# A change to a kernel

A Trainium2 kernel in raw Bass. Each change is traced through the code before it is run; then its result is given, and at the end why.

## The inputs

From the reference program:

~~~python
D_MODEL = 1024
BATCH = 1
SEQ = 128
DEPTH = 4
DEC_BATCH = 1
DEC_SEQ = 256
PAST_LEN = 128
GRID_W = 64
N_MIXERS = 3
N_ATTN_LAYERS = (DEPTH + 2) // 3
N_POOL_LAYERS = (DEPTH + 1) // 3
N_RET_LAYERS = DEPTH // 3
HEAD_DIM = 128
N_HEADS = D_MODEL // HEAD_DIM
N_KV_HEADS = 2
Q_BLOCK = 128
ROPE_THETA = 10000.0
POOL_WINDOWS = (2, 4, 8, 16)
POOL_GROUP = D_MODEL // 4
RET_HEADS = 8
RET_DK = D_MODEL // RET_HEADS
RET_DV = 2 * RET_DK
RET_CHUNK = 128
N_GROUPS = 4
EXPERTS_PER_GROUP = 4
N_EXPERTS = N_GROUPS * EXPERTS_PER_GROUP
D_EXPERT = 256
TOP_K_IN_GROUP = 2
EPS = 1e-6
kernel_name = 'hybrid_diffusion_trunk_step'
~~~

The reference program's inputs, by name, type and shape:

~~~text
x_prompt: float32 [1, 128, 1024]
x_sample: float32 [1, 256, 1024]
cache_k: float32 [1, 2, 128, 2, 128]
cache_v: float32 [1, 2, 128, 2, 128]
state_ret: float32 [1, 1, 2, 8, 128, 256]
c: float32 [1, 1024]
c_ctx: float32 [1024]
norm1: float32 [4, 1024]
norm2: float32 [4, 1024]
w_ada: float32 [4, 1024, 6144]
b_ada: float32 [4, 6144]
attn_w_qkv: float32 [2, 1024, 1536]
attn_q_norm: float32 [2, 128]
attn_k_norm: float32 [2, 128]
attn_w_o: float32 [2, 1024, 1024]
pool_w: float32 [1, 4, 256, 256]
pool_scale: float32 [1, 1024]
ret_w_in: float32 [1, 1024, 6144]
ret_decay_logit: float32 [1, 2, 8]
ret_norm: float32 [1, 2048]
ret_w_out: float32 [1, 2048, 1024]
moe_w_router_g: float32 [4, 1024, 4]
moe_b_router_g: float32 [4, 4]
moe_w_router_e: float32 [4, 1024, 16]
moe_b_router_e: float32 [4, 16]
moe_w_gate: float32 [4, 16, 1024, 256]
moe_w_up: float32 [4, 16, 1024, 256]
moe_w_down: float32 [4, 16, 256, 1024]
norm_f: float32 [1024]
~~~

## The kernel

This version passes the check below. Parts that the changes do not touch are left out, as marked.

~~~python
from contextlib import ExitStack
import numpy as np
D = 1024
KD = D // 128
SEQ, DEC, PAST = 128, 256, 128
TILES = (SEQ + DEC) // 128
T = TILES * 128
COND = (0, 1, 1)
DEPTH = 4
HEADS, KV, HD = 8, 2, 128
NQKV = (HEADS + 2 * KV) * HD
NQK = HEADS + KV
RH, RK, RV = 8, 128, 256
GROUPS, PER = 4, 4
EXPERTS = GROUPS * PER
FE = 256
CAP = 64
SLOTS = 2 * CAP
# ... lines 19 to 24 left out
EPS = 1e-6
# ... lines 26 to 31 left out
def shape_constants():
    p = np.arange(128, dtype=np.float32)
    ident = np.eye(128, dtype=np.float32)
# ... lines 35 to 50 left out
    scale = np.float32(RK ** -0.5)
# ... lines 52 to 59 left out
    rope = np.stack([np.stack([cos, cos], 2), np.stack([-sin, sin], 2)], 1).reshape(2, 128, 2 * 128)
    rope = np.ascontiguousarray(rope.transpose(1, 0, 2))
# ... lines 62 to 67 left out
def build_trunk(nc, A, O, depth=DEPTH):
    import concourse.bass as bass
    from concourse import mybir
    F, R, I32 = mybir.dt.float32, mybir.dt.float32r, mybir.dt.int32
    ALU, ACT, AX = mybir.AluOpType, mybir.ActivationFunctionType, mybir.AxisListType
    ds = bass.ds
    PE, V, S, G = nc.tensor, nc.vector, nc.scalar, nc.gpsimd
    size = lambda shape: 4 * int(np.prod(shape))
# ... lines 76 to 81 left out
    def keep(name, shape, dt=F):
        return place(name, shape, dt)[0]
# ... lines 84 to 88 left out
    dn_ring = [keep(f"down_weights{i}", [2, D]) for i in range(4)]
    dn2_at = dn_at + 2 * size([2, D])
    gate_bc = keep("gate_bc", [2, D])
    tmp_at = top[0]
    tmp = keep("residual_term", [2, 512])
    mraw = keep("ada_raw", [DEPTH, 48, 2])
    mods = keep("mods", [48, 2])
    kb = keep("const_base", [3 * 128 + 2 + 4 + QUADS - 1 + 64 + STEPS + EXPERTS * EXPERTS + UNITS + 2 * EXPERTS])
    vecs = keep("vector_rows", [3, 128])
    vT = keep("vectors", [96 + 192])
    cond32 = keep("cond_columns", [KD, 32])
    wr = keep("router_weights", [DEPTH, KD, 32])
    rb = keep("router_bias", [DEPTH, 20])
# ... lines 102 to 107 stand in the diff
    unit_ids = keep("unit_experts", [DEPTH, UNITS], I32)
# ... lines 109 to 115 stand in the diff
    def region(*items, start=base):
        out, at = [], start
        for name, shape, *dt in items:
            t, at = place(name, shape, *(dt or [F]), at=at)
# ... lines 120 to 129 stand in the diff
    (oT, qT), _ = region(("oT", [HEADS, T]), ("qT", [HEADS, T]))
    (hp, win_a, win_b, icnt), _ = region(("h_padded", [KD, PW]), ("win_a", [2, PW]), ("win_b", [2, PW]),
                                         ("inv_count", [4, PW]), start=mix0)
    (uT,), dn_end = region(("pool_u", [KD, PW]), start=dn2_at)
    assert dn_end <= dn2_at + 2 * size([2, D])
    (yTo, rMT), dn_end = region(("yT_odd", [RH, T]), ("ret_mask", [RH, 128]), start=dn2_at)
# ... lines 136 to 147 stand in the diff
    assert dn_end <= dn_at + 2 * size([2, D])
    (yTe,), _ = region(("yT_even", [RH, T]))
    (hlo,), _ = region(("h_lo", [TILES, D], R))
# ... lines 151 to 158 stand in the diff
                                   start=mod_at)
    assert hg_end <= mod_at + size([4, D])
    (ofin,), _ = region(("y_final", [TILES, D]), start=mix0)
    y_rows = nc.dram_tensor("y_by_slot", (EXPERTS * CAP + UNITS * SUB, D), F, kind="Internal").ap()
    ident, tri, iota = kb[:, 0:128], kb[:, 128:256], kb[:, 256:384]
# ... lines 164 to 173 left out
    ps = [nc.alloc_psum_tensor(f"bank{i}", [128, 512], F) for i in range(8)]
    sems = {}
    def sem(name):
        if name not in sems:
            sems[name] = nc.alloc_semaphore(name)
        return sems[name]
# ... lines 180 to 223 left out
        CREDIT.update(ret_in_sb=1, ret_gate_sb=1, ret_yT_sb=1, ret_O_ps=1, state_stored=16)
# ... lines 225 to 228 left out
    def atleast(eng, name, n):
        eng.wait_ge(sem(name), n + CREDIT.get(name, 0))
# ... lines 231 to 282 left out
        for half in range(2):
# ... lines 284 to 291 left out
    def _(sp):
# ... lines 293 to 326 left out
        for l in range(depth):
# ... lines 328 to 338 left out
            if l % 3 == 2:
# ... lines 340 to 353 left out
                sp.wait_ge(sem("ret_y"), RH)
# ... lines 355 to 415 left out
            sp.dma_start(dst, ofin[:, t, :]).then_inc(sem("stored"), 16)
        sp.wait_ge(sem("stored"), 16 * TILES)
# ... lines 418 to 429 stand in the diff
            last = PE.matmul(ps[bank][:, q * 128:(q + 1) * 128],
# ... lines 431 to 445 stand in the diff
        for kk in range(2):
            for g in range(4):
# ... lines 448 to 450 left out
    def pe_ada_columns(pe, idx, bank=4):
# ... lines 452 to 482 left out
    def pe_attention(pe, l):
        f, a = first_panel["mix", l], l // 3
        def turn(heads, banks):
            for h in heads:
                b = ps[banks[h % len(banks)]]
                done = NQK * a + h
                if h - heads[0] >= len(banks):
                    pe.wait_ge(sem("qkT_sb"), done + 1 - len(banks))
                for t in range(TILES):
                    last = PE.transpose(b[:, t * 128:(t + 1) * 128], qkv[:, t, h * HD:(h + 1) * HD], ident)
                if h >= HEADS:
                    last = PE.transpose(b[:, 384:512], ckv[:, 0, (h - HEADS) * HD:(h - HEADS + 1) * HD], ident)
                last.then_inc(sem("qkT_ps"), 1)
# ... lines 496 to 499 left out
        pe.wait_ge(sem("hT_dve"), KD // 2 * (2 * l + 1))
        pe.wait_ge(sem("hT_act"), KD // 2 * (2 * l + 1))
        for i in range(3):
            panel_landed(pe, f + i)
            if i == 1 and l:
                pe.wait_ge(sem("gate_bc"), 4 * (2 * l + 1))
            if i == 2:
                pe.wait_ge(sem("qkv_sb"), 9 * a + 3)
            for t in range(TILES):
                pe_project(pe, f + i, t, KD, lambda k, t: hT[:, k, t * 128:(t + 1) * 128], (0, 4, 0)[i] + t)
                if l or i or t:
                    ada_turn(FIRST_ADA + 3 * i + t)
# ... lines 512 to 521 stand in the diff
        turn(range(0, HEADS), (4, 5, 6))
        if l == 0:
# ... lines 524 to 532 stand in the diff
        pe.wait_ge(sem("qk_ready"), 3 * TILES * (a + 1))
        turn(range(HEADS, NQK), (0, 1))
        pe.wait_ge(sem("qkT_sb"), NQK * (a + 1))
        def scores(h):
# ... lines 537 to 539 left out
            PE.matmul(ps[b0][:, 0:128], qT[:, h, 0:128], kT[:, g, 0:128], start=True, stop=True)
            PE.matmul(ps[b0][:, 128:512], qT[:, h, 128:256], kT[:, g, 128:512], start=True, stop=True)
            PE.matmul(ps[b0 + 1][:, 0:384], qT[:, h, 256:384], kT[:, g, 128:512], start=True, stop=True)\
# ... lines 543 to 588 left out
        if l == 0:
            pe_static_columns(pe, STATIC_ADA - 1)
# ... lines 591 to 598 stand in the diff
            for t in range(TILES):
# ... lines 600 to 606 left out
    def pe_retention(pe, l):
        f = first_panel["mix", l]
# ... lines 609 to 616 stand in the diff
                pe.wait_ge(sem(f"ada_landed{2 + j}"), 48 * (STATIC_ADA // 2) + 48 * h)
# ... lines 618 to 646 left out
        def mix(h):
# ... lines 648 to 674 left out
            PE.matmul(ps[5][:, 0:256], rqb[:, 1, :], rs0[:, 1, :], start=False, stop=True).then_inc(sem("ret_O_ps"), 1)
# ... lines 676 to 697 left out
        for half in range(2):
# ... lines 699 to 709 left out
    def pe_route(pe, l):
        n = 2 * l + 1
        pe.wait_ge(sem("hT_dve"), KD // 2 * (n + 1))
        pe.wait_ge(sem("hT_act"), KD // 2 * (n + 1))
        pe.wait_ge(sem("router_pad"), 1)
        pe.wait_ge(sem("router_landed"), 64 * DEPTH)
        for kk in range(2):
            for g in range(4):
# ... lines 718 to 728 stand in the diff
            PE.matmul(ps[2][:, t * 16:(t + 1) * 16], tri, asg[:, t, :], start=True, stop=t == 0)
            for u in range(t):
                PE.matmul(ps[2][:, t * 16:(t + 1) * 16], ones[:], asg[:, u, :], start=False, stop=u == t - 1)
# ... lines 732 to 738 stand in the diff
                last = PE.matmul(ps[half][:], Pm[:, j, t, :], part[:, t, half * 512:half * 512 + 512],
                                 start=t == 0 and n == 0, stop=t == TILES - 1 and n == 1)
        last.then_inc(sem(signal), 1)
    def pe_gathered_T(pe, signal):
        for k in range(KD):
            last = PE.transpose(ps[k // 4][:, (k % 4) * 128:(k % 4) * 128 + 128],
                                hgt[:].rearrange("p (c k) -> p k c", k=KD)[:, k, :], ident)
# ... lines 746 to 765 left out
        pe.wait_ge(sem("row_P"), n + 1)
# ... lines 767 to 801 left out
        for half in range(2):
# ... lines 803 to 821 left out
        for half in range(2):
# ... lines 823 to 833 left out
    def _(pe):
        pe.wait_ge(sem("vec_landed"), 32)
        pe.wait_ge(sem("const_landed"), 16)
        for a in range(3):
            last = PE.transpose(ps[0][:, a * 96:(a + 1) * 96], vecs[0:96, a, :], ident[0:96, 0:96])
# ... lines 839 to 844 left out
        for l in range(depth):
# ... lines 846 to 859 stand in the diff
                pe_row(pe, l, q)
# ... lines 861 to 864 left out
        pe.wait_ge(sem("rstd"), TILES * (2 * depth + 1))
        for half in range(2):
            for q in range(4):
                last = PE.matmul(ps[4 + half][:, q * 128:(q + 1) * 128],
                                 vT[:, 72 + 4 * half + q:73 + 4 * half + q].broadcast_to([128, 128]), ident,
# ... lines 870 to 878 left out
    def _(dve):
        step = Order(dve, "dve_step")
# ... lines 881 to 898 left out
        def ada_mod(l, idx, p, bank=4):
            atleast(dve, "ada_col", idx + 1)
# ... lines 901 to 916 stand in the diff
                    last = V.tensor_scalar(hT_out(l, sub, k, c), src, mod_col(1 + 3 * sub, k, c),
                                           mod_col(3 * sub, k, c), ALU.mult, ALU.add)
                last.then_inc(sem("hT_dve"), 1)
        def residual(l, order):
            b = prj_base[l] + (3 * TILES if l % 3 == 0 else 0)
            dve.wait_ge(sem("gate_bc"), 4 * (2 * l + 1))
            for m in range(2 * TILES):
# ... lines 924 to 929 left out
                V.tensor_tensor(tmp[:, m % 2, :], ps[3 * half + t][:], gate_bc[:, COND[t], half * 512:half * 512 + 512],
                                ALU.mult).then_inc(sem("mix_term"), 1)
        def attention(l):
# ... lines 933 to 937 left out
            for i, (h0, h1) in enumerate(((0, 4), (4, 8), (8, NQK))):
# ... lines 939 to 949 left out
                for t in range(TILES):
# ... lines 951 to 966 left out
                    V.tensor_tensor(qkv[:, t, o], qkv[:, t, o], ropet[:, o], ALU.add).then_inc(sem("qk_ready"), 1)
# ... lines 968 to 971 left out
            def maxima(h):
# ... lines 973 to 978 left out
                V.tensor_scalar(mx[:, 2 + h % 2, :], mx[:, h % 2, :], -float(HD) ** -0.5, None, ALU.mult).then_inc(sem("neg_max"), 1)
# ... lines 980 to 995 left out
        def pool(l):
            dve.wait_ge(sem("pool_pads"), 1)
            dve.wait_ge(sem("hT_dve"), KD // 2 * (2 * l + 1))
            dve.wait_ge(sem("hT_act"), KD // 2 * (2 * l + 1))
            dve.wait_ge(sem("count_landed"), 16)
            for g, win in enumerate(WINDOWS):
# ... lines 1002 to 1012 left out
                V.tensor_tensor(uT[:, 2 * g:2 * g + 2, PAD:PW - PAD], dst[:, :, PAD:PW - PAD],
                                hp[:, 2 * g:2 * g + 2, PAD:PW - PAD], ALU.subtract).then_inc(sem("pool_u"), 1)
                dve.wait_ge(sem("pool_u"), g + 1)
        def decay_tables():
# ... lines 1017 to 1033 left out
            for h in range(RH):
# ... lines 1035 to 1037 left out
                V.tensor_tensor(rMT[:, h, :], rMT[:, h, :], rof[:, h % 2, 0:128], ALU.add).then_inc(sem("mask_done"), 1)
        def retention(l):
            decay_tables()
            dve.wait_ge(sem("mask_exp"), 2 * RH + 1)
            dve.wait_ge(sem("mask_done"), RH)
            with dve.Fori(0, RH) as h:
                step.enter(h, 5)
                dve.wait_ge(sem("ret_qkv"), h + 1)
                V.tensor_copy(rqkv[:, 1, :], ps[1][:]).then_inc(sem("ret_in_sb"), 1)
# ... lines 1047 to 1052 left out
                V.tensor_copy(rqT[:], ps[5][:, 0:T]).then_inc(sem("ret_T_sb"), 1)
# ... lines 1054 to 1082 left out
                V.tensor_tensor(rof[:], rof[:], rg[:], ALU.mult).then_inc(sem("ret_y"), 1)
# ... lines 1084 to 1094 left out
        def route(l):
# ... lines 1096 to 1123 left out
            for t in range(TILES):
                last = V.tensor_tensor(asg[:, t, :].rearrange("p (g e) -> p g e", g=4),
# ... lines 1126 to 1135 stand in the diff
        counted, excl = rt[:, 480:544], rt[:, 544:560]
        def units(l):
# ... lines 1138 to 1148 left out
            step(V.tensor_tensor(excl, incl, nov, ALU.subtract))
# ... lines 1150 to 1158 left out
            step(V.tensor_tensor(uprod, b(excl), numbers, ALU.is_gt))
            step(V.tensor_tensor(ue[:], ue[:], uprod, ALU.subtract))
# ... lines 1161 to 1166 stand in the diff
            step(V.tensor_reduce(rank_u[:, t, :], uprod, AX.X, ALU.add))
            step(V.tensor_tensor(rank_u[:, t, :], rank_u[:, t, :], first, ALU.subtract))
# ... lines 1169 to 1178 left out
        def token_slots(l):
# ... lines 1180 to 1195 left out
            step(last)
            for i, oh in enumerate((oh1, oh2)):
# ... lines 1198 to 1213 stand in the diff
                last = V.tensor_tensor(Pm[:, j, t, :].rearrange("p (s c) -> p s c", s=units_n),
                                       iota[:, 0:width].unsqueeze(1).broadcast_to([128, units_n, width]),
# ... lines 1216 to 1237 left out
        def row(l, q):
# ... lines 1239 to 1244 left out
            V.tensor_tensor(act[:], ps[2][:, FE:2 * FE], silu[:], ALU.mult).then_inc(sem("row_act"), 1)
# ... lines 1246 to 1248 left out
        def more(n, p):
# ... lines 1250 to 1252 left out
            V.tensor_tensor(act[:], ps[2][:, FE:2 * FE], silu[:], ALU.mult).then_inc(sem("o_act"), 1)
        def combine(l):
            for t in range(TILES):
# ... lines 1256 to 1258 left out
                term = V.tensor_tensor(ytok[:, 1, t, :], ytok[:, 1, t, :], gate_bc[:, COND[t], :], ALU.mult)
# ... lines 1260 to 1264 left out
        dve.wait_ge(sem("vT_ps"), 1)
        V.memset(cond32[:], 0.0)
# ... lines 1267 to 1273 stand in the diff
                collect(0, 0, FIRST_ADA)
                finish_mods(0, (0, 1))
# ... lines 1276 to 1281 left out
            elif l % 3 == 1:
                pool(l)
            else:
                retention(l)
            residual(l, step)
# ... lines 1287 to 1296 stand in the diff
            units(l)
            shares(l)
            for q in range(ROWS):
# ... lines 1300 to 1302 left out
                elif q <= TILES:
                    unit_ranks(q - 1)
            more_quads(dve, more, passes, l)
            dve.wait_ge(sem("gate_bc"), 4 * (2 * l + 2))
# ... lines 1307 to 1313 stand in the diff
            for half in range(2):
                o = slice(half * 512, half * 512 + 512)
                last = V.scalar_tensor_tensor(ofin[:, t, o], x[:, t, o], rstd[:, t:t + 1], ps[4 + half][:], ALU.mult, ALU.mult)
            last.then_inc(sem("final_ready"), 1)
    @block.scalar
    def _(act_e):
        e = act_e
        step = Order(e, "act_step")
        def sum_squares(n):
            if n == 0:
                e.wait_ge(sem("x_landed"), 32)
            if n:
                e.wait_ge(sem("msq"), TILES * n)
            for t in range(TILES):
                if n % 2:
# ... lines 1329 to 1348 stand in the diff
                for c, src in enumerate((ps[k % 4][:, 0:128], ps[k % 4][:, 128:T])):
# ... lines 1350 to 1366 stand in the diff
            S.activation(mpan[:], ps[bank][:, 0:ADA_N], ACT.Copy).then_inc(sem("ada_evac"), 1)
        def attention(l):
            a = l // 3
            e.dma_start(ckv[:, 0, :], A["cache_k"][0, a].rearrange("s h d -> s (h d)")).then_inc(sem("cache_landed"), 16)
            e.dma_start(ckv[:, 1, :], A["cache_v"][0, a].rearrange("s h d -> s (h d)")).then_inc(sem("cache_landed"), 16)
            e.dma_start(gqk[:, 0, :], A["attn_q_norm"][a:a + 1, :].broadcast_to([128, HD])).then_inc(sem("attn_landed"), 16)
            e.dma_start(gqk[:, 1, :], A["attn_k_norm"][a:a + 1, :].broadcast_to([128, HD])).then_inc(sem("attn_landed"), 16)
            e.dma_start(rope[:], A["k_rope"]).then_inc(sem("attn_landed"), 32)
            def panel_rows(i):
                for t in range(TILES):
                    e.wait_ge(sem("proj_done"), prj_base[l] + 3 * i + t + 1)
                    S.activation(qkv[:, t, i * 512:(i + 1) * 512], ps[(0, 4, 0)[i] + t][:], ACT.Copy).then_inc(sem("qkv_sb"), 1)
                    if l == 0:
# ... lines 1380 to 1388 stand in the diff
                    e.dma_start(y_rows[SLOTS * (ROWS + p):SLOTS * (ROWS + p + 1), :], tmp[:].rearrange("p a n -> p (a n)"))\
                        .then_inc(sem("zeros_stored"), 16)
# ... lines 1391 to 1398 stand in the diff
                if h < HEADS:
                    S.activation(qT[:, h, :], b[:, 0:T], ACT.Copy).then_inc(sem("qkT_sb"), 1)
                else:
                    S.activation(kT[:, h - HEADS, 0:128], b[:, 0:128], ACT.Copy)
                    S.activation(kT[:, h - HEADS, 128:256], b[:, 384:512], ACT.Copy)
                    S.activation(kT[:, h - HEADS, 256:512], b[:, 128:384], ACT.Copy).then_inc(sem("qkT_sb"), 1)
            e.dma_start(O["new_cache_k"][0, a].rearrange("s h d -> s (h d)"), qkv[:, 0, HEADS * HD:NQK * HD])\
                .then_inc(sem("cache_stored"), 16)
            e.dma_start(O["new_cache_v"][0, a].rearrange("s h d -> s (h d)"), qkv[:, 0, NQK * HD:])\
                .then_inc(sem("cache_stored"), 16)
            def soft(h):
# ... lines 1410 to 1414 left out
                for u, (src, lo, hi) in enumerate(units):
                    S.activation(prob[:, h % 2, lo:hi], src, ACT.Exp, bias=stat[:, 6 + 3 * (h % 2) + u:7 + 3 * (h % 2) + u],
                                 scale=float(HD) ** -0.5, accum_out=stat[:, 12 + 3 * (h % 2) + u:13 + 3 * (h % 2) + u])\
                        .then_inc(sem("prob"), 1)
            def probs_T(h):
# ... lines 1420 to 1423 left out
                S.activation(probT[:, h % 2, 0:512], ps[4][:], ACT.Copy).then_inc(sem("probT_sb"), 1)
                e.wait_ge(sem("probT_ps"), 2 * n + 2)
                S.activation(probT[:, h % 2, 512:896], ps[5][:, 0:384], ACT.Copy).then_inc(sem("probT_sb"), 1)
# ... lines 1427 to 1429 left out
            for h in range(HEADS):
# ... lines 1431 to 1439 left out
                S.activation(oT[:, h, :], ps[6][:, 0:T], ACT.Copy).then_inc(sem("oT_sb"), 1)
                if l == 0:
                    ada_copy(20 + 3 * h, 7)
            if l == 0:
                for idx in range(42, STATIC_ADA):
# ... lines 1445 to 1451 stand in the diff
            e.wait_ge(sem("decay_in"), 1)
            S.activation(rsm[:, 32:48], rsm[:, 16:32], ACT.Exp).then_inc(sem("decay_exp"), 1)
            e.wait_ge(sem("log_decay"), 1)
            lgc = lambda d, h: rsm[:, 96 + 8 * d + h:97 + 8 * d + h]
            for h in range(RH):
                if h >= 2:
                    e.wait_ge(sem("mask_done"), h - 1)
                S.activation(rMT[:, h, :], kret[:, 0:128], ACT.Exp, scale=lgc(0, h)).then_inc(sem("mask_exp"), 1)
                S.activation(rof[:, h % 2, 0:128], kret[:, 256:384], ACT.Exp, scale=lgc(1, h)).then_inc(sem("mask_exp"), 1)
                S.activation(rdf[:, h, :], kret[:, 512:640], ACT.Exp, scale=lgc(0, h))
                S.activation(rdb[:, h, :], kret[:, 640:768], ACT.Exp, scale=lgc(1, h))
            S.activation(rsm[:, 112:120], rsm[:, 96:104], ACT.Exp, scale=kret[:, 768:769])
            S.activation(rsm[:, 120:128], rsm[:, 104:112], ACT.Exp, scale=kret[:, 769:770])
            S.activation(rsm[:, 128:144], rsm[:, 96:112], ACT.Exp, scale=128.0).then_inc(sem("mask_exp"), 1)
            st_in, st_out = A["state_ret"], O["new_state_ret"]
            e.wait_ge(sem("mask_done"), RH)
            with e.Fori(0, RH) as h:
                atleast(e, "ret_O_ps", h)
                e.dma_start(rs0[:], st_in[0, 0, :, ds(h, 1)].rearrange("a o k v -> k (a o) v")).then_inc(sem("state_in"), 16)
                e.wait_ge(sem("ret_qkv"), h + 1)
                for t in (0, 2):
                    S.activation(rqkv[:, t, :], ps[t][:], ACT.Copy).then_inc(sem("ret_in_sb"), 1)
                e.wait_ge(sem("ret_gate"), h + 1)
                S.activation(rg[:, 0:2, :], ps[3][:].rearrange("p (t v) -> p t v", t=2), ACT.Silu)
                S.activation(rg[:, 2, :], ps[4][:, 0:256], ACT.Silu).then_inc(sem("ret_gate_sb"), 1)
                e.wait_ge(sem("ret_T_ps"), h + 1)
                S.activation(rkT[:], ps[6][:, 0:T], ACT.Copy).then_inc(sem("ret_T_sb"), 1)
                e.wait_ge(sem("ret_U_ps"), h + 1)
                atleast(e, "state_stored", 16 * h)
                S.activation(rso[:], ps[5][:].rearrange("p (a v) -> p a v", a=2), ACT.Copy).then_inc(sem("ret_state_out"), 1)
                e.wait_ge(sem("ret_state_out"), h + 1)
                e.dma_start(st_out[0, 0, :, ds(h, 1)].rearrange("a o k v -> k (a o) v"), rso[:]).then_inc(sem("state_stored"), 16)
# ... lines 1484 to 1486 left out
                for c in range(2):
                    e.wait_ge(sem("ret_yT_ps"), 2 * h + c + 1)
                    S.activation((yTe, yTo)[c][:, ds(h, 1), :].rearrange("p o t -> p (o t)"), ps[6 - c][:, 0:T], ACT.Copy)\
                        .then_inc(sem("ret_yT_sb"), 1)
        def route(l):
# ... lines 1492 to 1501 stand in the diff
            n = ROWS * l + q
            e.wait_ge(sem("row_gather"), 2 * n + 1)
            if n:
                e.wait_ge(sem("row_hT"), n)
            S.activation(hgt[:, 0:512], ps[0][:], ACT.Copy).then_inc(sem("row_hgt_act"), 1)
        def row_turned(l, q):
# ... lines 1508 to 1511 left out
            S.activation(hg[:, q % 2, 0:4, :], ps[0][:].rearrange("p (k s) -> p k s", k=4), ACT.Copy).then_inc(sem("row_hg_act"), 1)
        def row(l, q):
# ... lines 1514 to 1517 left out
            S.activation(silu[:], ps[2][:, 0:FE], ACT.Silu).then_inc(sem("row_silu"), 1)
# ... lines 1519 to 1523 left out
            S.activation(actT[:], ps[3][:, 0:256].rearrange("p (c s) -> p c s", c=2), ACT.Copy).then_inc(sem("row_actT_sb"), 1)
            if rows_of(l, q):
                e.wait_ge(sem(f"y_stored{par}"), 16 * rows_of(l, q))
            for half in range(2):
                e.wait_ge(sem("row_down"), 2 * n + half + 1)
                S.activation(ybuf[:, par, half * 512:half * 512 + 512], ps[6 + half][:], ACT.Copy).then_inc(sem("row_y"), 1)
# ... lines 1530 to 1532 left out
            e.dma_start(y_rows[SLOTS * q:SLOTS * q + SLOTS, :], ybuf[:, par, :]).then_inc(sem(f"y_stored{par}"), 16)
        def more(n, p):
            atleast(e, "o_gather", 2 * n + 2)
            S.activation(hgt[:, 0:512], ps[0][:], ACT.Copy)
            S.activation(hgt[:, 512:1024], ps[1][:], ACT.Copy).then_inc(sem("o_hgt"), 1)
            atleast(e, "o_hT", n + 1)
            S.activation(hg[:, 1, 0:4, :], ps[0][:].rearrange("p (k s) -> p k s", k=4), ACT.Copy)
            S.activation(hg[:, 1, 4:8, :], ps[1][:].rearrange("p (k s) -> p k s", k=4), ACT.Copy).then_inc(sem("o_hg"), 1)
            atleast(e, "o_gateup", n + 1)
            S.activation(silu[:], ps[2][:, 0:FE], ACT.Silu).then_inc(sem("o_silu"), 1)
            atleast(e, "o_actT", n + 1)
            S.activation(actT[:], ps[3][:, 0:256].rearrange("p (c s) -> p c s", c=2), ACT.Copy).then_inc(sem("o_actT_sb"), 1)
            atleast(e, "o_down", n + 1)
            S.activation(ybuf[:, 1, 0:512], ps[6][:], ACT.Copy)
            S.activation(ybuf[:, 1, 512:1024], ps[7][:], ACT.Copy).then_inc(sem("o_y"), 1)
            atleast(e, "o_y", n + 1)
            e.dma_start(y_rows[ds(SLOTS * ROWS + SLOTS * p, SLOTS), :], ybuf[:, 1, :]).then_inc(sem("o_stored"), 16)
            atleast(e, "o_stored", 16 * n + 16)
        def scale_rows(l):
            for t in range(TILES):
                e.wait_ge(sem(f"y_gathered{t}"), 32 * (l + 1))
                S.activation(ytok[:, 0, t, :], ytok[:, 0, t, :], ACT.Copy, scale=rt[:, 403 + t:404 + t]).then_inc(sem("y_scaled"), 1)
# ... lines 1555 to 1568 left out
        for l in range(depth):
            norm(l, 0)
            if l:
                gate(2 * l)
            if l % 3 == 0:
# ... lines 1574 to 1582 stand in the diff
            row_gathered(l, 0)
            row_turned(l, 0)
# ... lines 1585 to 1593 left out
    def _(pool):
        for name, c in CREDIT.items():
            pool.sem_inc(sem(name), c)
        def inverse_root(n):
            for t in range(TILES):
                pool.wait_ge(sem("msq"), TILES * n + t + 1)
                G.tensor_tensor(rstd[:, t:t + 1], msq[:, t:t + 1], hpow[:, 0:1], ALU.pow).then_inc(sem("rstd"), 1)
        def combine(l):
# ... lines 1602 to 1609 left out
            for t in range(TILES - 1):
                pool.wait_ge(sem("moe_term"), (TILES - 1) * l + t + 1)
                G.tensor_tensor(x[:, t, :], x[:, t, :], ytok[:, 1, t, :], ALU.add).then_inc(sem(f"moe_added{t}"), 1)
        G.memset(wr[:, :, :, 20:32], 0.0).then_inc(sem("router_pad"), 1)
        G.memset(tmp[:], 0.0).then_inc(sem("zeros"), 1)
        pool.wait_ge(sem("const_landed"), 16)
        for l in range(depth):
# ... lines 1617 to 1623 left out
            elif l % 3 == 1:
                for lo, hi in ((0, POFF[0]), (POFF[0] + SEQ, POFF[1]), (POFF[1] + DEC, PW)):
                    last = G.memset(hp[:, :, lo:hi], 0.0)
                last.then_inc(sem("pool_pads"), 1)
            else:
                with pool.Fori(0, RH) as h:
                    pool.wait_ge(sem("ret_var"), h + 1)
                    G.tensor_tensor(rsm[:, 176:179], rsm[:, 172:175], hpow[:, 0:3], ALU.pow).then_inc(sem("ret_rstd"), 1)
            for m in range(2 * TILES):
                half, t = m // TILES, m % TILES
                o = slice(half * 512, half * 512 + 512)
# ... lines 1635 to 1643 stand in the diff
_INS = ["x_prompt", "x_sample", "cache_k", "cache_v", "state_ret", "w_ada", "b_ada", "attn_w_qkv", "attn_q_norm",
        "attn_k_norm", "attn_w_o", "pool_w", "ret_w_in", "ret_decay_logit", "ret_norm", "ret_w_out",
        "moe_w_router_g", "moe_b_router_g", "moe_w_router_e", "moe_b_router_e", "moe_w_gate", "moe_w_up", "moe_w_down"]
_OUTS = {"y_prompt": (1, SEQ, D), "y_sample": (1, DEC, D), "new_cache_k": (1, 2, SEQ, KV, HD),
         "new_cache_v": (1, 2, SEQ, KV, HD), "new_state_ret": (1, 1, 2, RH, RK, RV)}
# ... lines 1649 to 1666 left out
~~~

## The check

Each version is built for the chip and then run in the instruction-level simulator with its race detector on. The run must end, and the outputs must be finite and agree with the reference within bounds. A version can fail by a data race, a semaphore race, a deadlock, NaN or inf, wrong values, a read of memory that it has not written, or a refusal by the build. The simulator fills memory that was never written with NaN and refuses most reads of bytes that still belong to an earlier tile.

## Change 1, to the kernel above

~~~diff
--- before.py
+++ after.py
@@ -102,6 +102,7 @@
     mpan = keep("ada_panel_rows", [ADA_N])
     ssq = keep("sum_squares", [4])
     msq = keep("mean_squares", [4])
+    diag = keep("rstd_diagonal", [TILES, 128])
     rstd = keep("rstd", [4])
     rankm = keep("rank_in_expert", [TILES, EXPERTS])
     extra = keep("more_quads", [2 * DEPTH], I32)
@@ -109,7 +110,7 @@
     slot_of_token = keep("slot_of_token", [2, TILES], I32)
     ones = keep("ones", [128])
     mod_at = top[0]
-    mod_bc = keep("mod_bc", [4, D])
+    keep("gather_place", [4, D])
     lpart = keep("logit_parts", [T])
     rt = keep("route_scratch", [640])
     base = top[0]
@@ -120,10 +121,11 @@
             out.append(t)
         assert at <= nc.sbuf_usable_end, (at, nc.sbuf_usable_end)
         return out, at
-    (xn, hT), mix0 = region(("xn", [TILES, D]), ("hT", [KD, T]))
-    (qkv, kT, ckv, rope, gqk, stat), att0 = region(
+    (sqx, _, _, hT), mix0 = region(("squares", [D]), ("unused", [D]), ("unused2", [D]), ("hT", [KD, T]))
+    (qkv, kT, ckv, rope), att0 = region(
         ("qkv", [TILES, NQKV]), ("kT", [KV, 512]), ("cache_rows", [2, KV * HD]), ("rope_tab", [2, 256]),
-        ("qk_gain", [2, HD]), ("attn_stat", [96]), start=mix0)
+        start=mix0)
+    (gqk, stat), _ = region(("qk_gain", [2, HD]), ("attn_stat", [96]), start=mod_at)
     (prob, probT), dn_end = region(("prob", [2, 896]), ("probT", [2, 896]), start=dn2_at)
     assert dn_end <= dn2_at + 2 * size([2, D])
     (sqv, ropet), _ = region(("qk_sq", [NQK * HD]), ("rope_t", [NQK * HD]), start=dn2_at)
@@ -136,12 +138,12 @@
     assert dn_end <= dn2_at + 2 * size([2, D])
     (rqT, rkT), tmp_end = region(("ret_qT", [T]), ("ret_kT", [T]), start=tmp_at)
     assert tmp_end <= tmp_at + size([2, 512])
-    (rqkv, rg, rkd, rqf, rqb, rST, rs0, rs1, rso, rof, kret,
-     rsm), _ = region(
+    (rqkv, rg, rkd, rqf, rqb, rST, rs0, rs1, rso, rof, kret), _ = region(
         ("ret_qkv_sb", [TILES, 512]), ("ret_gate", [TILES, RV]), ("ret_k_decayed", [4, RK]),
         ("ret_q_fwd", [2, 128]), ("ret_q_bwd", [2, 128]), ("ret_scoresT", [TILES, 128]),
         ("ret_state_in", [2, RV]), ("ret_state_mid", [2, RV]), ("ret_state_out", [2, RV]),
-        ("ret_o", [TILES, RV]), ("k_ret_sb", [6 * 128 + 2]), ("ret_small", [192]), start=mix0)
+        ("ret_o", [TILES, RV]), ("k_ret_sb", [6 * 128 + 2]), start=mix0)
+    (rsm,), _ = region(("ret_small", [192]), start=mod_at)
     rq, rk, rv = rqkv[:, :, 0:RK], rqkv[:, :, RK:2 * RK], rqkv[:, :, 2 * RK:512]
     (rnorm, rdf, rdb), dn_end = region(("ret_gain", [RH, RV]), ("ret_dec_f", [RH, 128]), ("ret_dec_b", [RH, 128]),
                                        start=dn_at)
@@ -151,8 +153,8 @@
     (ybuf, ue, rank_u), y_end = region(("y_rows", [2, D]), ("unit_expert_hot", [UNITS, EXPERTS]), ("unit_rank", [TILES, UNITS]),
                                        start=base + size([TILES, D]))
     assert y_end <= mix0
-    (htok, hhi, silu, act, actT), _ = region(
-        ("h_tok", [TILES, D]), ("h_hi", [TILES, D], R), ("silu", [FE]), ("act", [FE]), ("actT", [2, SLOTS]), start=mix0)
+    (silu, act, actT, hhi), _ = region(("silu", [FE]), ("act", [FE]), ("actT", [2, SLOTS]), ("h_hi", [TILES, D], R),
+                                       start=mix0 + size([TILES, D]) - size([4, FE]))
     (ytok,), _ = region(("y_of_token", [2, TILES, D]), start=mix0)
     uprod = lpart[:, 0:UNITS * EXPERTS].rearrange("p (u e) -> p u e", e=EXPERTS)
     (hgt, hg, Pm), hg_end = region(("h_gathered", [D]), ("hT_gathered", [2, KD, SLOTS]), ("P", [2, TILES, SLOTS], R),
@@ -418,12 +420,18 @@
         sp.wait_ge(sem("cache_stored"), 32 * ((depth + 2) // 3))
         atleast(sp, "state_stored", 16 * RH)
     def pe_norm(pe, n):
-        pe.wait_ge(sem("xn_ready"), TILES * (n + 1))
-        for k in range(KD):
-            if k >= 4:
-                pe.wait_ge(sem(("hT_dve", "hT_act")[k % 2]), KD // 2 * n + (k - 4) // 2 + 1)
-            for t in range(TILES):
-                last = PE.transpose(ps[k % 4][:, t * 128:(t + 1) * 128], xn[:, t, k * 128:(k + 1) * 128], ident)
+        def turn(t, k):
+            return PE.matmul(ps[k % 4][:, t * 128:(t + 1) * 128], x[:, t, k * 128:(k + 1) * 128], diag[:, t, :], start=True, stop=True)
+        for t in range(TILES):
+            pe.wait_ge(sem("diag"), TILES * n + t + 1)
+            for k in range(4):
+                last = turn(t, k)
+                if t == TILES - 1:
+                    last.then_inc(sem("hT_ps"), 1)
+        for k in range(4, KD):
+            pe.wait_ge(sem(("hT_dve", "hT_act")[k % 2]), KD // 2 * n + (k - 4) // 2 + 1)
+            for t in range(TILES):
+                last = turn(t, k)
             last.then_inc(sem("hT_ps"), 1)
     def pe_broadcast(bank, v, c, half):
         for q in range(4):
@@ -431,15 +439,10 @@
                              mods[:, v * KD + 4 * half + q, c:c + 1].broadcast_to([128, 128]), ident,
                              start=True, stop=True)
         return last
-    def pe_gate_bc(pe, n, v, bank0=4):
+    def pe_gate_bc(pe, n, v, banks):
         for c in range(2):
             for half in range(2):
-                pe_broadcast(bank0 + 2 * c + half, v, c, half).then_inc(sem("gate_ps"), 1)
-    def pe_mod_bc(pe, l, bank0=4):
-        for i in range(8):
-            if i >= 4:
-                pe.wait_ge(sem("mod_bc"), 8 * l + i - 3)
-            pe_broadcast(bank0 + i % 4, (4, 3)[i // 4], (i // 2) % 2, i % 2).then_inc(sem("mod_ps"), 1)
+                pe_broadcast(banks[2 * c + half], v, c, half).then_inc(sem("gate_ps"), 1)
     def pe_ada_product(pe, idx, src, bank=4):
         atleast(pe, "ada_evac", idx)
         atleast(pe, "ada_mod", idx)
@@ -512,10 +515,7 @@
                 else:
                     pe_static_product(pe, FIRST_ADA)
         pe.wait_ge(sem("qkv_sb"), 9 * a + 6)
-        if l:
-            pe_mod_bc(pe, l)
-            pe.wait_ge(sem("mod_bc"), 8 * (l + 1))
-        else:
+        if l == 0:
             ada_turn(15)
         pe.wait_ge(sem("cache_landed"), 32 * (a + 1))
         pe.wait_ge(sem("qk_ready"), 3 * TILES * a + 2 * TILES)
@@ -524,9 +524,7 @@
             pe_static_columns(pe, 15)
             pe.wait_ge(sem("mods_ready"), 2)
             pe.wait_ge(sem("qkv_sb"), 9 * a + 9)
-            pe_mod_bc(pe, l, 0)
-            pe.wait_ge(sem("mod_bc"), 8)
-            pe_gate_bc(pe, 0, 2, 0)
+            pe_gate_bc(pe, 0, 2, (0, 1, 2, 3))
             pe.wait_ge(sem("gate_bc"), 4)
             pe_static_product(pe, 16)
             ada_turn(17)
@@ -591,8 +589,6 @@
     def pe_pool(pe, l):
         f = first_panel["mix", l]
         pe.wait_ge(sem("gate_bc"), 4 * (2 * l + 1))
-        pe_mod_bc(pe, l)
-        pe.wait_ge(sem("mod_bc"), 8 * (l + 1))
         panel_landed(pe, f)
         for half in range(2):
             pe.wait_ge(sem("pool_u"), 2 * half + 2)
@@ -609,8 +605,6 @@
         pe.wait_ge(sem("hT_dve"), KD // 2 * (2 * l + 1))
         pe.wait_ge(sem("hT_act"), KD // 2 * (2 * l + 1))
         pe.wait_ge(sem("gate_bc"), 4 * (2 * l + 1))
-        pe_mod_bc(pe, l)
-        pe.wait_ge(sem("mod_bc"), 8 * (l + 1))
         def ada_steps(h):
             idx = (l + 1) * ADA_P + 2 * h
             def product(j):
@@ -718,11 +712,20 @@
                 last = PE.matmul(ps[2][32 * g:32 * g + 32, 0:T], wr[:, l, 2 * g + kk, :], hT[:, 2 * g + kk, :],
                                  start=kk == 0, stop=kk == 1)
         last.then_inc(sem("logit_parts_ps"), 1)
+        def tokens(m):
+            half, t = divmod(m, TILES)
+            for k in range(4):
+                last = PE.transpose(ps[(0, 1, 4, 5, 6, 7)[m]][:, k * 128:(k + 1) * 128],
+                                    hT[:, 4 * half + k, t * 128:(t + 1) * 128], ident)
+            last.then_inc(sem("h_tokens"), 1)
+        for m in range(TILES):
+            tokens(m)
         pe.wait_ge(sem("logit_parts"), l + 1)
         for t in range(TILES):
             last = PE.matmul(ps[3][:, t * 20:(t + 1) * 20], lpart[:, t * 128:(t + 1) * 128], quad[:, 0:20], start=True, stop=True)
         last.then_inc(sem("logits"), 1)
-        pe_gate_bc(pe, n, 5)
+        for m in range(TILES, 2 * TILES):
+            tokens(m)
         pe.wait_ge(sem("assigned"), l + 1)
         asg = rt[:, 96:96 + TILES * EXPERTS].rearrange("p (t e) -> p t e", t=TILES)
         for t in range(TILES):
@@ -732,7 +735,6 @@
         for t in range(TILES):
             last = PE.matmul(ps[2][:, 48:64], ones[:], asg[:, t, :], start=t == 0, stop=t == TILES - 1)
         last.then_inc(sem("ranks"), 1)
-        pe.wait_ge(sem("gate_bc"), 4 * (n + 1))
     def pe_gather(pe, j, half, signal):
         for t in range(TILES):
             for n, part in enumerate((hhi, hlo)):
@@ -846,14 +848,18 @@
             pe.wait_ge(sem("mods_ready"), l + 2 if l else 1)
             pe_norm(pe, 2 * l)
             if l:
-                pe_gate_bc(pe, 2 * l, 2)
+                pe_gate_bc(pe, 2 * l, 2, (4, 5, 6, 7))
             (pe_attention, pe_pool, pe_retention)[l % 3](pe, l)
             if l == 0:
                 atleast(pe, "ada_mod", STATIC_ADA)
+            pe.wait_ge(sem("mix_term"), 6 * l + 3)
+            pe_gate_bc(pe, 2 * l + 1, 5, (0, 1, 2, 6))
+            pe.wait_ge(sem("gate_bc"), 4 * (2 * l + 2))
             pe_norm(pe, 2 * l + 1)
             pe_route(pe, l)
-            pe.wait_ge(sem("h_lo"), TILES * (l + 1))
+            pe.wait_ge(sem("h_lo"), 2 * TILES * l + TILES)
             pe_row_gather(pe, l, 0, 0)
+            pe.wait_ge(sem("h_lo"), 2 * TILES * (l + 1))
             pe_row_gather(pe, l, 0, 1)
             pe_row_T(pe, l, 0)
             for q in range(ROWS):
@@ -901,16 +907,16 @@
             V.tensor_tensor(mraw[:, l, ds(3 * p, 3), :], ps[bank][:, ADA_N:ADA_N + 6].rearrange("q (c o) -> q c o", c=3),
                             biasT[:, ds(l * 48 + 3 * p, 3)].unsqueeze(2).broadcast_to([128, 3, 2]), ALU.add)\
                 .then_inc(sem("ada_mod"), 1)
-        def mean_square(n):
+        def diagonals(n):
             for t in range(TILES):
                 dve.wait_ge(sem("ssq"), TILES * n + t + 1)
                 V.tensor_scalar(msq[:, t:t + 1], ssq[:, t:t + 1], 1.0 / D, EPS, ALU.mult, ALU.add).then_inc(sem("msq"), 1)
+                dve.wait_ge(sem("rstd"), TILES * n + t + 1)
+                V.tensor_scalar(diag[:, t, :], ident, rstd[:, t:t + 1], None, ALU.mult).then_inc(sem("diag"), 1)
         def norm(l, sub):
             n = 2 * l + sub
             if n:
-                mean_square(n)
-            if sub == 1:
-                token_major(l, 0)
+                diagonals(n)
             for k in range(0, KD, 2):
                 dve.wait_ge(sem("hT_ps"), KD * n + k + 1)
                 for c, src in enumerate((ps[k % 4][:, 0:128], ps[k % 4][:, 128:T])):
@@ -1126,10 +1132,10 @@
                                        ohg[:, t, :].unsqueeze(2).broadcast_to([128, 4, 4]),
                                        les2[:, t, :].unsqueeze(1).broadcast_to([128, 4, 4]), ALU.mult)
             last.then_inc(sem("assigned"), 1)
-            dve.wait_ge(sem("h_hi"), TILES * (l + 1))
-            V.tensor_tensor(hlo[:, 2, :], htok[:, 2, :], hhi[:, 2, :].bitcast(F), ALU.subtract).then_inc(sem("h_lo"), 1)
             step(V.tensor_tensor(ein[:, :, 0:4], lg[:, :, 0:4], b4(gmax), ALU.subtract))
             V.tensor_tensor(ein[:, :, 4], m2, m1, ALU.subtract).then_inc(sem("route_exp_in"), 1)
+            for m in range(TILES):
+                low_part(l, m)
             dve.wait_ge(sem("ranks"), l + 1)
             step(V.scalar_tensor_tensor(rk16, ps[2][:, 0:48].rearrange("p (t e) -> p t e", t=TILES), 1.0, asg, ALU.add, ALU.mult))
             step(V.tensor_scalar(rankm[:], rk16, -1.0, None, ALU.add))
@@ -1161,6 +1167,11 @@
             step(V.tensor_tensor(uprod, ue[:], b(excl), ALU.mult))
             step(V.tensor_reduce(first, uprod, AX.X, ALU.add))
             step(V.scalar_tensor_tensor(first, first, -float(SUB), unit_first, ALU.mult, ALU.add))
+        def low_part(l, m):
+            half, t = divmod(m, TILES)
+            o = slice(half * 512, half * 512 + 512)
+            dve.wait_ge(sem("h_hi"), 2 * TILES * l + m + 1)
+            V.tensor_tensor(hlo[:, t, o], ps[(0, 1, 4, 5, 6, 7)[m]][:], hhi[:, t, o].bitcast(F), ALU.subtract).then_inc(sem("h_lo"), 1)
         def unit_ranks(t):
             first = rt[:, 600:600 + UNITS]
             step(V.tensor_tensor(uprod, ue[:], rankm[:, t, :].unsqueeze(1).broadcast_to([128, UNITS, EXPERTS]), ALU.mult))
@@ -1198,16 +1209,6 @@
                 step(V.tensor_tensor(les2, oh, les, ALU.mult))
                 step(V.tensor_reduce(picked[:, i, :], les2, AX.X, ALU.add))
             V.tensor_copy(slot_of_token[:], picked).then_inc(sem("slots_known"), 1)
-        def token_major(l, t):
-            if t == 0:
-                if l % 3 == 0:
-                    dve.wait_ge(sem("cache_stored"), 32 * (l // 3 + 1))
-                elif l % 3 == 2:
-                    atleast(dve, "state_stored", 16 * RH)
-                dve.wait_ge(sem("mod_bc"), 8 * (l + 1))
-            dve.wait_ge(sem("xn_ready"), TILES * (2 * l + 1) + t + 1)
-            step(V.tensor_tensor(htok[:, t, :], xn[:, t, :], mod_bc[:, COND[t], :], ALU.mult))
-            V.tensor_tensor(htok[:, t, :], htok[:, t, :], mod_bc[:, 2 + COND[t], :], ALU.add).then_inc(sem("h_tok"), 1)
         def place(j, table, u, units_n, signal):
             width = SLOTS // units_n
             for t in range(TILES):
@@ -1267,7 +1268,7 @@
         V.memset(ones[:], 1.0)
         V.tensor_copy(vT[:], ps[0][:, 0:288]).then_inc(sem("vT_sb"), 1)
         dve.wait_ge(sem("vT_sb"), 1)
-        mean_square(0)
+        diagonals(0)
         passes = []
         for l in range(depth):
             if l == 0:
@@ -1287,10 +1288,10 @@
             if l == 0:
                 collect(2, 0, ADA_P)
             norm(l, 1)
-            token_major(l, 1)
-            token_major(l, 2)
             route(l)
             row_place(l, 0)
+            for m in range(TILES, 2 * TILES):
+                low_part(l, m)
             step(V.tensor_copy(counted, ps[2][:, 0:64]))
             row_gathered(l, 0)
             row_turned(l, 0)
@@ -1307,7 +1308,9 @@
             dve.wait_ge(sem("mix_added"), 6 * (l + 1))
             combine(l)
         n = 2 * depth
-        mean_square(n)
+        for t in range(TILES):
+            dve.wait_ge(sem("ssq"), TILES * n + t + 1)
+            V.tensor_scalar(msq[:, t:t + 1], ssq[:, t:t + 1], 1.0 / D, EPS, ALU.mult, ALU.add).then_inc(sem("msq"), 1)
         dve.wait_ge(sem("rstd"), TILES * (n + 1))
         dve.wait_ge(sem("normf_ps"), 1)
         for t in range(TILES):
@@ -1329,20 +1332,16 @@
                     e.wait_ge(sem("mix_added"), 6 * (n // 2) + TILES + t + 1)
                 elif n:
                     e.wait_ge(sem(f"moe_added{t}"), n // 2)
-                squares = xn[:, t, :] if n % 2 == 0 else \
+                squares = sqx[:] if n % 2 == 0 else \
                     (kT.rearrange("p g s -> p (g s)"), hp[:, 0:4].rearrange("p k s -> p (k s)"),
                      rqkv[:, 0:2].rearrange("p t n -> p (t n)"))[n // 2 % 3][:, 0:D]
-                if n % 2 and t:
+                if t:
                     e.wait_ge(sem("ssq"), TILES * n + t)
                 S.activation(squares, x[:, t, :], ACT.Square, accum_out=ssq[:, t:t + 1]).then_inc(sem("ssq"), 1)
         def norm(l, sub):
             n = 2 * l + sub
             if n:
                 sum_squares(n)
-            e.wait_ge(sem("ssq"), TILES * (n + 1))
-            for t in range(TILES):
-                e.wait_ge(sem("rstd"), TILES * n + t + 1)
-                S.activation(xn[:, t, :], x[:, t, :], ACT.Copy, scale=rstd[:, t:t + 1]).then_inc(sem("xn_ready"), 1)
             e.wait_ge(sem("mods_ready"), l + 2 if n else 1)
             for k in range(1, KD, 2):
                 e.wait_ge(sem("hT_ps"), KD * n + k + 1)
@@ -1350,17 +1349,12 @@
                     last = S.activation(hT_out(l, sub, k, c), src, ACT.Identity, bias=mod_col(3 * sub, k, c),
                                         scale=mod_col(1 + 3 * sub, k, c))
                 last.then_inc(sem("hT_act"), 1)
-        def gate(n, bank0=4):
+        def gate(n, banks=(4, 5, 6, 7)):
             for c in range(2):
                 for half in range(2):
                     e.wait_ge(sem("gate_ps"), 4 * n + 2 * c + half + 1)
-                    S.activation(gate_bc[:, c, half * 512:half * 512 + 512], ps[bank0 + 2 * c + half][:], ACT.Copy)\
+                    S.activation(gate_bc[:, c, half * 512:half * 512 + 512], ps[banks[2 * c + half]][:], ACT.Copy)\
                         .then_inc(sem("gate_bc"), 1)
-        def mod_copies(l, bank0=4):
-            for i in range(8):
-                e.wait_ge(sem("mod_ps"), 8 * l + i + 1)
-                S.activation(mod_bc[:, i // 2, (i % 2) * 512:(i % 2) * 512 + 512], ps[bank0 + i % 4][:], ACT.Copy)\
-                    .then_inc(sem("mod_bc"), 1)
         def ada_copy(idx, bank=4):
             e.wait_ge(sem("ada_product"), idx + 1)
             atleast(e, "ada_col", idx)
@@ -1380,9 +1374,7 @@
                         ada_copy(FIRST_ADA + 3 * i + t, 7)
             for i in range(3):
                 panel_rows(i)
-            if l:
-                mod_copies(l)
-            else:
+            if l == 0:
                 ada_copy(15, 7)
                 e.wait_ge(sem("zeros"), 1)
                 for p in range(QUADS - 1):
@@ -1391,8 +1383,7 @@
             for h in range(NQK):
                 b = ps[4 + h % 3] if h < HEADS else ps[h % 2]
                 if h == HEADS and l == 0:
-                    mod_copies(l, 0)
-                    gate(0, 0)
+                    gate(0, (0, 1, 2, 3))
                     ada_copy(16, 7)
                     ada_copy(17, 7)
                 e.wait_ge(sem("qkT_ps"), NQK * a + h + 1)
@@ -1445,7 +1436,6 @@
                     ada_copy(idx, 7)
         def retention(l):
             kr = A["k_ret"]
-            mod_copies(l)
             e.dma_start(kret[:], kr).then_inc(sem("ret_const"), 16)
             e.dma_start(rsm[:, 0:16], A["ret_decay_logit"].rearrange("l a h -> l (a h)").broadcast_to([128, 16])).then_inc(sem("ret_const"), 16)
             e.dma_start(rnorm[:].rearrange("p h v -> p (h v)"), A["ret_norm"].broadcast_to([128, RH * RV])).then_inc(sem("ret_const"), 16)
@@ -1492,10 +1482,12 @@
             n = 2 * l + 1
             e.wait_ge(sem("logit_parts_ps"), l + 1)
             S.activation(lpart[:], ps[2][:, 0:T], ACT.Copy).then_inc(sem("logit_parts"), 1)
-            for t in range(TILES):
-                e.wait_ge(sem("h_tok"), TILES * l + t + 1)
-                S.activation(hhi[:, t, :], htok[:, t, :], ACT.Copy).then_inc(sem("h_hi"), 1)
-            gate(n)
+            if l % 3 == 2:
+                atleast(e, "state_stored", 16 * RH)
+            for m in range(2 * TILES):
+                half, t = divmod(m, TILES)
+                e.wait_ge(sem("h_tokens"), 2 * TILES * l + m + 1)
+                S.activation(hhi[:, t, half * 512:half * 512 + 512], ps[(0, 1, 4, 5, 6, 7)[m]][:], ACT.Copy).then_inc(sem("h_hi"), 1)
             e.wait_ge(sem("route_exp_in"), l + 1)
             S.activation(rt[:, 385:400], rt[:, 370:385], ACT.Exp).then_inc(sem("route_exp"), 1)
         def row_gathered(l, q):
@@ -1574,9 +1566,10 @@
                 attention(l)
             elif l % 3 == 1:
                 e.dma_start(icnt[:], A["k_cnt"].rearrange("(o g) w -> o g w", o=1).broadcast_to([128, 4, PW])).then_inc(sem("count_landed"), 16)
-                mod_copies(l)
             else:
                 retention(l)
+            e.wait_ge(sem("mix_term"), 6 * (l + 1))
+            gate(2 * l + 1, (0, 1, 2, 6))
             norm(l, 1)
             route(l)
             S.preload_act_table(ACT.Silu)
@@ -1635,9 +1628,6 @@
                 pool.wait_ge(sem("mix_term"), 6 * l + m + 1)
                 G.tensor_tensor(x[:, t, o], x[:, t, o], tmp[:, m % 2, :], ALU.add).then_inc(sem("mix_added"), 1)
             inverse_root(2 * l + 1)
-            for t in range(2):
-                pool.wait_ge(sem("h_hi"), TILES * l + t + 1)
-                G.tensor_tensor(hlo[:, t, :], htok[:, t, :], hhi[:, t, :].bitcast(F), ALU.subtract).then_inc(sem("h_lo"), 1)
             combine(l)
         inverse_root(2 * depth)
     ctx.close()
~~~

### Trace

1. Hunks in order.
- New `diag` [3,128] (1536 B). `mod_bc` becomes the anonymous `gather_place`, same bytes.
- `xn` becomes `sqx` [D] plus filler. `gqk`, `stat` and `rsm` move to `mod_at`.
- `htok` is gone. `silu, act, actT, hhi` start at mix0 + 3072 − 1024 floats.
- `pe_norm` uses matmuls of `x` by `diag`, banks 0-3, sems `diag`, `hT_ps`.
- Gates get bank lists. `pe_mod_bc`, `mod_copies` and their waits go.
- The odd gate moves before norm 1, banks 0,1,2,6.
- `tokens(m)` transposes hT into banks 0,1,4,5,6,7, sem `h_tokens`. `h_hi` and `h_lo` now count 6 per layer.
- DVE: `diagonals`, `low_part`; `token_major` goes with its `cache_stored`, `state_stored`, `mod_bc` waits. ACT gains a `state_stored` wait for l%3==2. Pool loses its `hlo` work.

2. Space. From mix0, in floats: attention was 4608+1024+512+512+256+96 = 7008 and is 6656. Retention was 6978 and is 6786. The MoE list was 6912 and now ends at 2048+768+3072 = 5888. `diag` adds 384, so the larger of these two lists ends about 162 floats (648 B) higher than before. The base total is left out, so the assert cannot be evaluated; nothing printed shows it broken.

3. Is the new norm the right arithmetic? `PE.matmul(ps[k % 4][...], x[:, t, k*128:...], diag[:, t, :])` gives x.T @ diag: row = feature, column = token, scaled by that token's rstd. Each matmul has start and stop, so sharing a bank loses nothing. `hT_ps` rises at t=2 for k=0..3, then once each for k=4..7: 8 per norm, as before.

4. `diagonals`, n=0: DVE waits ssq 1, writes msq, waits rstd 1, writes diag 0, and so on. Pool's `inverse_root` steps per t on `msq` n·3+t+1, and ACT's squares at n=0 wait only on `x_landed` and earlier `ssq`, so there is no cycle. `ident` is loaded: DVE has passed `vT_ps`, raised after PE's `const_landed`. Could diag be rewritten while PE reads it for k=7? The next `ssq` comes from ACT after it has waited `hT_ps` for k=7, so the rewrite is ordered. The operands are SBUF fp32 with a [P,1] scalar, which the Trainium skill allows for VectorE.

5. Odd gate. PE waits `mix_term` 6l+3: the half-0 terms have read banks 0,1,2, while DVE still reads 3,4,5. Bank 6 last held oT or yT, whose ACT copies feed the output projection. ACT waits `mix_term` 6(l+1) before overwriting `gate_bc`, so all six residual reads are over. PE then waits `gate_bc` 4(2l+2) before reusing banks 0-3. `gate_ps` indices run 0,1,2,... in both programs. mods chunk 5: `mods_ready` ≥ 2 at l=0 is already waited in attention. The l=0 even gate uses banks 0-3 after `qkv_sb` 9; later layers keep 4-7 and wait before reuse.

6. Removed mod_bc waits on PE. For l=3, `turn(range(0, HEADS), (4,5,6))` needs banks 4-6 free: panel 1 is covered by `qkv_sb` 9a+6 and the gate banks by `gate_bc` 4(2l+1) at i==1. Pool and retention retain their `gate_bc` wait. That closes the banks.

7. Token banks. tokens 0..2 go to banks 0,1,4: norm's readers are finished by PE's `hT_dve`/`hT_act` waits, and bank 4's residual by the gate chain. tokens 3..5 go to 5,6,7: bank 6's gate copy was waited. m=0..2 is half 0 of all three tiles, so the first gather's `h_lo` wait of 6l+3 covers exactly the columns it reads and bank 0. The second waits 6(l+1), covering bank 1 too. Each `low_part` waits `h_hi` m+1, so ACT and DVE do not read one bank together. Feature order is (4·half+k)·128+p, the natural order the old htok had.

8. Could that queue order deadlock? PE issues tokens 3..5 before waiting `assigned`. ACT does all six h_hi before `route_exp_in`. DVE's first three low parts need only h_hi 3, and `ranks` follows `assigned`. No loop.

9. Moved buffers. `gqk`/`stat` use mod_at floats 0..352 and `rsm` 0..192, under `hgt`. The earlier layer's hgt reads precede ACT's `moe_added` waits, and the later hgt writes follow the whole mixer. `hhi` at 2816..5888 covers rso (4736..5248), still being read by the state store; `atleast(e, "state_stored", 16 * RH)` closes that for retention.

10. What did the removed `dve.wait_ge(sem("cache_stored"), 32 * (l // 3 + 1))` protect? The cache stores are DMAs issued by ACT that read `qkv[:, 0, HEADS*HD:]`, floats 1024..1536 from mix0. New users there: hhi starts at 2816 and silu/act/actT occupy 2048..2816, so neither touches 1024..1536. For those buffers the removal is safe.

11. `ytok`, however, still starts at mix0 with [2,3,1024]: `ytok[:, 0, 1, :]` is floats 1024..2048, straight over the source of both stores. It is filled by the row gathers counted in `y_gathered{t}`. Formerly those gathers came after DVE's cache wait, through htok, h_hi, the rows and the slot numbers. Now that chain runs through hT, h_tokens and h_hi without any engine having seen `cache_stored`. Engine progress after ACT issued the store does not by itself prove the store complete: by the Trainium skill's DMA page, the ordering a kernel author has is the completion semaphore, and placing both DMAs on the same queue is not a substitute.

12. Other waits on it: printed, only SP's last `sp.wait_ge(sem("cache_stored"), ...)`, after the final output stores. Pool's combine lines that issue the gathers are left out. Layer 1 also reuses this space through Pool's `G.memset(hp...)`, with no printed wait either, and layer 3's qkv copies on ACT follow likewise.

13. Forecast. Norm arithmetic, gate banks, token banks and counts hold. The fault met first should be in layer 0: a gather write to ytok tile 1 unordered with the cache-store reads of qkv tile 0. In time the store probably finished long before, so values would stay right; the race detector is what should object. Doubt remains over the unprinted gather lines and the space total.

Verdict before the run: it fails with a data race (chance of passing: 36 in 100).

### Result

The version passed the check. It also gave the right result on a Trainium2 chip.

## Why change 1 passed

A near version failed with a data race:

~~~text
PsumBankConflict: PSUM bank conflict (core 0): PE WRITE(bank0) and the earlier DVE READ(bank0) both use PSUM bank 0, partitions 0-31, and nothing orders them: the earlier instruction is DVE instruction #226 and engine PE is only synchronized with DVE instructions through #224.
Prior Instruction I-8870 : DVE TensorTensor wait:S[h_hi]>=5 out=[dt.float32r@h_lo_126_set+1536:[[3072, 128], [1, 512]]] in=[dt.float32@bank0_set:[[512, 128], [1, 512]], dt.float32@h_hi_133_set+1536:[[3072, 128], [1, 512]]] op=AluOpType.subtract  update:S[h_lo]++1
[cut]
~~~

From that version to this one:

~~~diff
--- before.py
+++ after.py
@@ -716,5 +716,5 @@
             half, t = divmod(m, TILES)
             for k in range(4):
-                last = PE.transpose(ps[(4, 5, 6, 7, 0, 1)[m]][:, k * 128:(k + 1) * 128],
+                last = PE.transpose(ps[(0, 1, 4, 5, 6, 7)[m]][:, k * 128:(k + 1) * 128],
                                     hT[:, 4 * half + k, t * 128:(t + 1) * 128], ident)
             last.then_inc(sem("h_tokens"), 1)
@@ -1172,5 +1172,5 @@
             o = slice(half * 512, half * 512 + 512)
             dve.wait_ge(sem("h_hi"), 2 * TILES * l + m + 1)
-            V.tensor_tensor(hlo[:, t, o], ps[(4, 5, 6, 7, 0, 1)[m]][:], hhi[:, t, o].bitcast(F), ALU.subtract).then_inc(sem("h_lo"), 1)
+            V.tensor_tensor(hlo[:, t, o], ps[(0, 1, 4, 5, 6, 7)[m]][:], hhi[:, t, o].bitcast(F), ALU.subtract).then_inc(sem("h_lo"), 1)
         def unit_ranks(t):
             first = rt[:, 600:600 + UNITS]
@@ -1483,8 +1483,10 @@
             e.wait_ge(sem("logit_parts_ps"), l + 1)
             S.activation(lpart[:], ps[2][:, 0:T], ACT.Copy).then_inc(sem("logit_parts"), 1)
+            if l % 3 == 2:
+                atleast(e, "state_stored", 16 * RH)
             for m in range(2 * TILES):
                 half, t = divmod(m, TILES)
                 e.wait_ge(sem("h_tokens"), 2 * TILES * l + m + 1)
-                S.activation(hhi[:, t, half * 512:half * 512 + 512], ps[(4, 5, 6, 7, 0, 1)[m]][:], ACT.Copy).then_inc(sem("h_hi"), 1)
+                S.activation(hhi[:, t, half * 512:half * 512 + 512], ps[(0, 1, 4, 5, 6, 7)[m]][:], ACT.Copy).then_inc(sem("h_hi"), 1)
             e.wait_ge(sem("route_exp_in"), l + 1)
             S.activation(rt[:, 385:400], rt[:, 370:385], ACT.Exp).then_inc(sem("route_exp"), 1)
~~~

The tightest place is the hand-over of banks 0 and 1 from `tokens` to the row gather. `pe_gather` writes `ps[half]`. PE issues half 0 after `pe.wait_ge(sem("h_lo"), 2 * TILES * l + TILES)`, which in layer 0 is only 3, and half 1 after 6.

With `(0, 1, 4, 5, 6, 7)[m]`, bank 0 is read by `low_part` m=0 and bank 1 by m=1. Their increments are `h_lo` 1 and 2, so the wait for 3 covers both DVE reads. m=0 to 2 are also the half-0 columns that the first gather consumes.

The near version used `(4, 5, 6, 7, 0, 1)`, which made m=4 the reader of bank 0. The message's DVE instruction #226 waits `S[h_hi]>=5` and writes `h_lo` at +1536, that is t=1, half 1, m=4. PE was synchronized only through #224. The PE instruction is cut from the message; it is likely the half-0 gather, which goes ahead at 3 while m=4 delivers the fifth increment.

The bank rule comes from the message. The Trainium skill's PSUM page agrees: two engines on one bank and quadrant at once collide, even at different columns. No chip run of the near version is shown.

The new `state_stored` wait also differs; the message does not test it.

The trace in hindsight. Steps 11 and 13 went wrong. The overlap is real: `ytok[:, 0, 1, :]` covers floats 1024 to 2048 and the cache stores read 1024 to 1536. But step 12 says "Pool's combine lines that issue the gathers are left out", and step 13 still rests the forecast on them. That no order existed was assumed, not shown.

The pass means the detector found no such race. Which line or rule orders the pair is not printed, so this remains open. Step 12's layer 1 `G.memset(hp` and layer 3 remarks are true of the printed lines, but they show no unordered pair.

Step 7 had the deciding reason, in the bank tuple and the two `h_lo` waits, but gave it too little weight.

Step 5's "Bank 6 last held oT or yT" omits the pool layer. There the last printed use is the even gate on banks 4 to 7, closed by `pe.wait_ge(sem("gate_bc"), 4 * (2 * l + 1))`.

The sums in step 2 recount correctly.

To carry over. When a change splits a semaphore wait so that a PSUM bank is reused part-way through a loop, check that the bank's last reader is among the iterations which the smaller count covers.
